# A change to a kernel

A Trainium2 kernel in raw Bass. Each change is traced through the code before it is run; then its result is given, and at the end why.

## The inputs

From the reference program:

~~~python
D_MODEL = 1024
BATCH = 1
SEQ = 512
DEPTH = 1
DEC_BATCH = 1
DEC_SEQ = 64
PAST_LEN = 256
CHUNK = 64
HEAD_DIM = 64
A_HEADS = 8
A_KV_HEADS = 2
A_GROUP = A_HEADS // A_KV_HEADS
WINDOW = 128
WIN_CHUNKS = WINDOW // CHUNK
B_HEADS = 8
FOX_BLOCK = 128
ROPE_THETA = 10000.0
ATTN_SCALE = HEAD_DIM ** -0.5
A_Q = A_HEADS * HEAD_DIM
A_KV = A_KV_HEADS * HEAD_DIM
B_W = B_HEADS * HEAD_DIM
IN_COLS = A_Q + 2 * A_KV + 3 * B_W + B_HEADS + 2 * D_MODEL
PEER_HEADS = 8
N_SUBKEYS = 128
N_EXPERTS = N_SUBKEYS * N_SUBKEYS
PEER_TOPK = 16
PEER_KEY_DIM = 256
PEER_HALF = PEER_KEY_DIM // 2
PEER_BLOCK = 128
RMS_EPS = 1e-6
FGATE_BIAS_INIT = 3.0
kernel_name = 'hybrid_swa_fox_peer_stream_step'
_drawn_inputs = setup_inputs
def setup_inputs(seed: int = 0) -> dict:
    key = jax.random.key(seed)
    ks = jax.random.split(key, 20)
    f32 = jnp.float32
    def nrm(k, shape, scale):
        return jax.random.normal(k, shape, f32) * scale
    swa_rows = min(WINDOW, PAST_LEN)
    return {
        'x_prompt': nrm(ks[0], (BATCH, SEQ, D_MODEL), 1.0),
        'x_sample': nrm(ks[1], (DEC_BATCH, DEC_SEQ, D_MODEL), 1.0),
        'cache_swa_k': nrm(ks[2], (DEPTH, DEC_BATCH, swa_rows, A_KV_HEADS, HEAD_DIM), 1.0),
        'cache_swa_v': nrm(ks[3], (DEPTH, DEC_BATCH, swa_rows, A_KV_HEADS, HEAD_DIM), 1.0),
        'cache_fox_k': nrm(ks[4], (DEPTH, DEC_BATCH, PAST_LEN, B_HEADS, HEAD_DIM), 1.0),
        'cache_fox_v': nrm(ks[5], (DEPTH, DEC_BATCH, PAST_LEN, B_HEADS, HEAD_DIM), 1.0),
        'cache_fox_logf': jax.nn.log_sigmoid(FGATE_BIAS_INIT + nrm(ks[6], (DEPTH, DEC_BATCH, PAST_LEN, B_HEADS), 0.5)),
        'g_mix': 1.0 + nrm(ks[7], (DEPTH, D_MODEL), 0.02),
        'w_in': nrm(ks[8], (DEPTH, D_MODEL, IN_COLS), D_MODEL ** -0.5),
        'b_fgate': FGATE_BIAS_INIT + nrm(ks[9], (DEPTH, B_HEADS), 0.1),
        'sinks': nrm(ks[10], (DEPTH, A_HEADS), 0.5),
        'w_a_out': nrm(ks[11], (DEPTH, A_Q, D_MODEL), A_Q ** -0.5),
        'w_b_out': nrm(ks[12], (DEPTH, B_W, D_MODEL), B_W ** -0.5),
        'w_out': nrm(ks[13], (DEPTH, D_MODEL, D_MODEL), D_MODEL ** -0.5),
        'g_ffn': 1.0 + nrm(ks[14], (DEPTH, D_MODEL), 0.02),
        'w_pq': nrm(ks[15], (DEPTH, D_MODEL, PEER_HEADS * PEER_KEY_DIM), D_MODEL ** -0.5),
        'peer_sub_keys': nrm(ks[16], (DEPTH, PEER_HEADS, 2, N_SUBKEYS, PEER_HALF), PEER_HALF ** -0.5),
        'peer_u': nrm(ks[17], (DEPTH, N_EXPERTS, D_MODEL), D_MODEL ** -0.5),
        'peer_v': nrm(ks[18], (DEPTH, N_EXPERTS, D_MODEL), 0.2),
        'g_final': 1.0 + nrm(ks[19], (D_MODEL,), 0.02),
    }
def setup_inputs(seed=0):
    import zlib
    import numpy as np
    out = dict(_drawn_inputs(seed))
    spreads = {}
    factors = {'cache_fox_logf': 44.352, 'g_mix': 2.846, 'sinks': 64.0, 'g_ffn': 11.28, 'g_final': 7.998}
    for name, (base, spread) in spreads.items():
        noise = np.random.default_rng([zlib.crc32(name.encode()), seed]).standard_normal(out[name].shape)
        drawn = base * np.exp(spread * noise) if base else spread * noise
        out[name] = __import__('jax').numpy.asarray(drawn.astype(out[name].dtype))
    for name, factor in factors.items():
        out[name] = (out[name] * factor).astype(out[name].dtype)
    return out
~~~

## The kernel

This version passes the check below. Parts that the changes do not touch are left out, as marked.

~~~python
from contextlib import ExitStack
import numpy as np
import concourse.bass as bass
from concourse import mybir
ALU = mybir.AluOpType
ACT = mybir.ActivationFunctionType
AX_X = mybir.AxisListType.X
F32 = mybir.dt.float32
U32 = mybir.dt.uint32
P = 128
D = 1024
KC = D // P
SEQ, DEC, PAST = 512, 64, 256
HD = 64
HEADS = 8
KV = 2
GRP = HEADS // KV
WINDOW = 128
SCALE = HD ** -0.5
EPS = 1e-6
MASKED = -1e30
REPLACED = -3e38
TILES = 5
ROWS = [P, P, P, P, DEC]
PART = {"A": (0, 1), "B": (2, 3, 4)}
TOKENS = {"A": 256, "B": 320}
TOPK = 16
NSUB = 128
GROUP = TOPK
RING = 8
DIAGS = 4
GROUPS_A = 2 * HEADS
GROUPS = GROUPS_A + 2 * HEADS + HEADS // 2
UNROLLED = 24
RATE_A, RATE_B = 1.75, 1.26
ATTENTION_COST, SELECT_COST = 1.0, 0.75
PROJ = [("qa", 0), ("qa", 1), ("kv", 0), ("qb", 0), ("qb", 1), ("kb", 0), ("kb", 1), ("vb", 0), ("vb", 1)]
PC = 256
STAGED = ("qa", "kv", "qb", "kb")
VECTOR_SLOTS = (3, 7, 11, 15)
STAGES = 4
BANKS = 4
TRI = 896
C_IDENT, C_CAUSAL, C_FOLD, C_COS, C_SIN, C_IOTA, C_END = 0, 128, 256, 512, 672, 832, 848
def part_of(t):
    return "A" if t in PART["A"] else "B"
def column_of(t):
    return P * (t - PART[part_of(t)][0])
def group_place(g):
    if g < GROUPS_A:
        return g % 2, g // 2
    n = g - GROUPS_A
    return (2 + n // HEADS, n % HEADS) if n < 2 * HEADS else (4, 2 * (n - 2 * HEADS))
def slots_of_pe(g):
    return [j for j in range(GROUP) if g >= GROUPS_A or j not in VECTOR_SLOTS]
def pe_before(g):
    n = len(VECTOR_SLOTS)
    if isinstance(g, int) and g < GROUPS_A:
        return g * (GROUP - n)
    return g * GROUP - GROUPS_A * n
def branches(part):
    return [(t, br) for t in PART[part] for br in ("swa", "fox")]
def units(part):
    return [(t, br, h) for t, br in branches(part) for h in range(HEADS)]
def branch_number(t, br):
    return 2 * t + (br == "fox")
def unit_number(t, br, h):
    return branch_number(t, br) * HEADS + h
def attention_items(part):
    n = len(units(part))
    out = []
    for v in range(n + 2):
        out.append((("att", part, v), 1.0))
        if v >= 9 and (v - 9) % 8 == 0:
            out.append((("ytr",) + branches(part)[(v - 9) // 8], 1.0))
    return out
def merge_items(part):
    n = TOKENS[part]
    us = n * 4 / 2400
    out = [(("gate", part, m, w), us * (KC if w < 2 else KC // 2)) for m in range(KC) for w in (0, 2, 1, 3)]
    for q in range(4):
        for t in PART[part]:
            out.append((("wout", part, q, t), KC * 256 * 4 / 2400))
            if q == 3:
                out.append((("norm", 5 + t), 2.0))
    return out
def project_items(part):
    out, waiting = [], None
    for n, (c, half) in enumerate(PROJ):
        for t in PART[part]:
            out.append((("proj", n, t), KC * PC * 4 / 2400))
            if waiting:
                out.append((("tr",) + waiting, 0.5))
            last = half == 1 or c == "kv"
            waiting = (c, t) if last and c in STAGED else None
    return out
def select_items(g):
    return [("score", g), ("halves", g), ("sums", g), ("places", g), ("weights", g)]
def plan():
    before = [("norm", 0), ("norm", 1)]
    inserted = {4: [("norm", 2)], 8: [("norm", 3)], 11: [("norm", 4)], 14: [("forget", t) for t in range(TILES)],
                17: [("logf",)]}
    for n, (item, _) in enumerate(project_items("A")):
        before.append(item)
        before += inserted.get(n, [])
    before.append(("cumulate",))
    before += [i for i, _ in attention_items("A")]
    before += [i for i, _ in merge_items("A")]
    before += [("query", "A", 0, 0), ("query", "A", 0, 1)]
    before += select_items(0) + select_items(1)
    rest = project_items("B") + [(i, ATTENTION_COST) for i, _ in attention_items("B")] + merge_items("B")
    for h in range(HEADS):
        rest += [(("query", "B", h, p), KC * TOKENS["B"] * 4 / 2400) for p in range(2)]
        for g in (GROUPS_A + h, GROUPS_A + HEADS + h):
            rest += [(i, SELECT_COST) for i in select_items(g)]
        if h % 2 == 0:
            rest.append((("even", h // 2), 0.4))
        else:
            rest += [(i, SELECT_COST) for i in select_items(GROUPS_A + 2 * HEADS + h // 2)]
    slots = {}
    budget = 0.0
    for s in range(UNROLLED):
        for j in range(2, GROUP):
            here = slots.setdefault((s, j), [])
            if j < 4 and s % 2 == 0 and s // 2 + 1 < HEADS:
                here.append(("query", "A", s // 2 + 1, j - 2))
                budget -= KC * TOKENS["A"] * 4 / 2400
            if 5 <= j < 15 and j % 2 and s + 2 < GROUPS_A:
                here.append(select_items(s + 2)[(j - 5) // 2])
            if s in (18, 19) and j == 4:
                here.append(("norm", 10 + s - 18))
            budget = min(budget + (RATE_A if s <= GROUPS_A else RATE_B), 3.0)
            while budget > 0 and rest:
                if rest[0][0][0] == "score" and (s, j) <= (GROUPS_A - 3, 13):
                    break
                item, cost = rest.pop(0)
                here.append(item)
                budget -= cost
    slots.setdefault((UNROLLED - 1, GROUP - 1), []).extend(i for i, _ in rest)
    return before, slots
# ... lines 141 to 151 left out
        _, part, v = item
        us = units(part)
# ... lines 154 to 158 left out
        if 0 <= v - 2 < len(us):
            out.append(("values",) + us[v - 2])
        return out
    return []
def weight_piece(item):
    if item[0] == "gate":
        return ("merge", item[1], 2 * item[2] + item[3] % 2)
    if item[0] == "wout":
        return ("wout", item[1], item[2])
    if item[0] == "query":
        return ("query", item[1], item[2])
    if item[0] == "proj":
        return ("proj", part_of(item[2]), item[1])
    return None
def layer(nc, x_prompt, x_sample, w_proj, w_forget, w_merge, w_out, w_pq, sub_keys,
# ... lines 174 to 176 left out
    before, slots = plan()
# ... lines 178 to 183 left out
    for item in order:
# ... lines 185 to 187 left out
    for item in order:
# ... lines 189 to 200 left out
    with ExitStack() as ctx:
        def sb(name, shape, dt=F32):
            return ctx.enter_context(nc.sbuf_tensor(name, shape, dt))
        def sem(name):
            return ctx.enter_context(nc.semaphore(name))
        qx = sb("qx", [P, 5120])
# ... lines 207 to 210 left out
        hT = {"A": sb("hT_A", [P, KC, 256]), "B": sb("hT_B", [P, KC, 320])}
# ... lines 212 to 216 left out
        h2 = {"A": sb("h2_A", [P, 2, D]), "B": kk[:, 0:3072].rearrange("p (t d) -> p t d", d=D)}
# ... lines 218 to 222 left out
        mixed = shared[:].rearrange("p (k n) -> p k n", k=KC)
# ... lines 224 to 243 left out
        picked = sb("picked", [P, 2, TOPK])
        small = sb("small", [P, 4])
        experts = sb("experts", [P, GROUPS * GROUP], U32)
        gates = sb("gates", [P, GROUPS * GROUP])
        work = sb("work", [P, 1536])
        probs, probsT, y_rows = work[:, 0:512], work[:, 512:1024], work[:, 1024:1536]
        gate_sig = work[:, 0:640].rearrange("p (w n) -> p w n", w=2)
        gate_tmp = work[:, 640:1280].rearrange("p (w n) -> p w n", w=2)
        const = sb("const", [P, C_END])
        ident = const[:, C_IDENT:C_IDENT + P]
        causal = const[:, C_CAUSAL:C_CAUSAL + P]
        fold = const[:, C_FOLD:C_FOLD + 2 * P].rearrange("p (w n) -> p w n", w=2)
        cos = const[:, C_COS:C_COS + 160].rearrange("p (t n) -> p t n", t=TILES)
        sin = const[:, C_SIN:C_SIN + 160].rearrange("p (t n) -> p t n", t=TILES)
# ... lines 258 to 262 left out
        sink = sb("sink", [P, HEADS])
        neg_sink = sb("neg_sink", [P, HEADS])
        raw_f = sb("raw_f", [P, TILES, HEADS])
        f_tmp = sb("f_tmp", [P, 6, TILES * HEADS])
        logf = sb("logf", [P, TILES, HEADS])
# ... lines 268 to 284 left out
        bank = [ctx.enter_context(nc.psum_tensor(f"bank{i}", [P, 512], F32)) for i in range(BANKS)]
        summed = [[ctx.enter_context(nc.psum_tensor(f"summed{a}{b}", [P, 512], F32)) for b in range(2)]
# ... lines 287 to 291 left out
        cache_loaded = sem("cache_loaded")
# ... lines 293 to 305 left out
        mixed_ready = sem("mixed_ready")
# ... lines 307 to 324 left out
        def bank_of(job):
            return bank[jobs[job] % BANKS]
        def full(eng, job):
            n = jobs[job]
            eng.wait_ge(bank_full[n % BANKS], n // BANKS + 1)
        def used(eng, job):
            n = jobs[job]
            eng.wait_ge(bank_used[n % BANKS], n // BANKS + 1)
        def release(job):
            return bank_used[jobs[job] % BANKS]
        def piece_ap(w):
            return w_ring[:, pieces[w] % 2, :]
        def x_of(t):
            return x_part[part_of(t)][:, t - PART[part_of(t)][0], :]
        def h2_of(t):
            return h2[part_of(t)][:, t - PART[part_of(t)][0], :]
        def key_span(t, br):
            if br == "swa":
                if t == 4:
                    return kaT_s, 0, [(P, cache_va[:, :]), (DEC, va[0:DEC, 4, :])]
                first = max(t - 1, 0)
                return kaT, P * first, [(P, va[:, i, :]) for i in range(first, t + 1)]
            if t == 4:
                return kbT_s, 0, [(P, cache_vb[:, 0, :]), (P, cache_vb[:, 1, :]), (DEC, vb[0:DEC, 4, :])]
            return kbT, 0, [(P, vb[:, i, :]) for i in range(t + 1)]
        def group_x(g, offset=None):
            return x_part["B"][:, offset, :] if offset is not None else x_of(group_place(g)[0])
        def group_h(g, offset=None):
            return h2["B"][:, offset, :] if offset is not None else h2_of(group_place(g)[0])
        def stage_stores(c, t):
            return int(c == "kb" or (c == "kv" and t >= 3))
        def stores_of_stage(b, upto=None):
            keys = [k for k, n in staged_number.items() if n % STAGES == b and (upto is None or n < upto)]
            return 16 * sum(stage_stores(*k) for k in keys)
        block = ctx.enter_context(nc.Block())
        @block.sync
        def _(sp):
            def load_x_tmp(t):
                if t >= 2:
                    sp.wait_ge(normed, t - 1)
                src = x_prompt[P * t:P * t + P, :] if t < 4 else x_sample
                sp.dma_start(x_tmp[0:ROWS[t], t % 2, :], src).then_inc(x_tmp_loaded[t % 2], 16)
            by_number = sorted(pieces, key=pieces.get)
            def load_piece(n):
                kind, part, i = by_number[n]
                if n >= 2:
                    full(sp, last_job[by_number[n - 2]])
                src = {"proj": w_proj, "merge": w_merge, "wout": w_out, "query": w_pq}[kind][i]
                sp.dma_start(w_ring[:, n % 2, 0:src.shape[1]], src).then_inc(w_loaded[n % 2], 16)
# ... lines 374 to 383 left out
            load_x_tmp(4)
            sp.dma_start(w_f, w_forget).then_inc(cache_loaded, 16)
            for dst, src in ((bias_f[:], b_fgate.partition_broadcast(P)), (sink[:], sinks.partition_broadcast(P)),
                             (tri, tri_d), (cache_f[:], fox_logf), (kaT_s[:, 0:WINDOW], swa_kT),
                             (kbT_s[:, :, 0:PAST], fox_kT), (cache_va[:], swa_v), (cache_vb[:], fox_v)):
                sp.dma_start(dst, src).then_inc(cache_loaded, 16)
            for dst, src in ((s_swa_k, swa_k), (s_swa_v, swa_v)):
                sp.dma_start(dst[0:WINDOW - DEC, :], src[DEC:WINDOW, :]).then_inc(outputs_stored, 16)
            for n, w in enumerate(by_number):
                kind, part, i = w
# ... lines 394 to 396 left out
                if n == len(PROJ):
                    sp.dma_start(keysT[:], sub_keys).then_inc(keys_loaded, 16)
                    sp.wait_ge(normed, 5)
                    sp.dma_start(g_row[:], g_ffn.partition_broadcast(P)).then_inc(g_loaded, 16)
                former, part = by_number[n - 1][0:2]
                if former == "merge" and by_number[n - 1][2] == 2 * KC - 1:
                    full(sp, ("gate", part, KC - 1, 3))
                    for t in PART[part]:
                        if t < 4:
                            sp.dma_start(x_of(t), x_prompt[P * t:P * t + P, :]).then_inc(x_loaded, 16)
                        else:
                            for half in range(2):
                                sp.dma_start(x_of(t)[DEC * half:DEC * half + DEC, :], x_sample).then_inc(x_loaded, 16)
                if w == ("query", "B", 0):
                    sp.wait_ge(normed, 10)
                    sp.dma_start(g_row[:], g_final.partition_broadcast(P)).then_inc(g_loaded, 16)
            for t in range(TILES):
                sp.wait_ge(normed, 11 + t)
                dst = y_prompt[P * t:P * t + P, :] if t < 4 else y_sample
                sp.dma_start(dst, h2_of(t)[0:ROWS[t], :]).then_inc(y_stored, 16)
            sp.wait_ge(y_stored, 16 * TILES)
        @block.gpsimd
        def _(pool):
            def copy_indices(g, dst, number, looped=False):
                nc.gpsimd.tensor_copy(dst, experts[:, bass.ds(g * GROUP, GROUP)]).then_inc(idx_copied, 1)
                pool.wait_ge(idx_copied, number)
                if looped:
                    pool.sem_inc(paced, 1)
            def gather(table, ring, landed, idx, j, looped):
                if looped:
                    pool.sem_inc(paced, 1)
                nc.gpsimd.indirect_dma_start(
                    ring[:, j % RING, :], None, table,
                    bass.IndirectOffsetOnAxis(idx[:, j:j + 1], 0)).then_inc(landed[j % RING], 16)
            def gather_u(g, par, j, looped=False):
                pool.wait_ge(u_free, g * GROUP + (j + 1))
                gather(peer_u, u_ring, u_landed, idx_u[:, par, :], j, looped)
            def gather_v(g, par, j, looped=False):
                if looped:
                    pool.wait_ge(v_free, pe_before(g) + (j + 1 - RING))
                elif g * GROUP + j >= RING:
                    g0, j0 = divmod(g * GROUP + j - RING, GROUP)
                    if j0 in slots_of_pe(g0):
                        pool.wait_ge(v_free, pe_before(g0) + slots_of_pe(g0).index(j0) + 1)
                    else:
                        pool.wait_ge(v_taken, len(VECTOR_SLOTS) * g0 + VECTOR_SLOTS.index(j0) + 1)
                gather(peer_v, v_ring, v_landed, idx_v[:, par, :], j, looped)
# ... lines 444 to 466 left out
        def _(pe):
            def take_bank(job):
                n = jobs[job]
                if n >= BANKS:
                    pe.wait_ge(bank_used[n % BANKS], n // BANKS)
                return bank_of(job)
            def done(ins, job):
                ins.then_inc(bank_full[jobs[job] % BANKS], 1)
            def front(item):
# ... lines 476 to 543 left out
                elif kind == "ytr":
                    _, t, br = item
                    pe.wait_ge(y_ready, branch_number(t, br) + 1)
                    ps = take_bank(item)
                    for b in range(4):
                        mm = nc.tensor.transpose(ps[:, P * b:P * b + ROWS[t]], y_rows[0:ROWS[t], P * b:P * b + P],
                                                 ident[0:ROWS[t], 0:ROWS[t]])
                    done(mm, item)
                elif kind == "gate":
                    _, part, m, w4 = item
                    n = TOKENS[part]
                    if m == 0 and w4 == 0:
                        for t, br in branches(part):
                            used(pe, ("ytr", t, br))
                    ps = take_bank(item)
                    piece = piece_ap(w)
                    if w4 < 2:
                        wv = piece[:, 0:KC * P].rearrange("p (k n) -> p k n", k=KC)
                        for k in range(KC):
                            mm = nc.tensor.matmul(ps[:, 0:n], wv[:, k, :], hT[part][:, k, :],
# ... lines 564 to 566 left out
                        for k in range(4):
                            mm = nc.tensor.matmul(ps[:, 0:n], wv[:, k, :], qT[part][:, 4 * (w4 - 2) + k, :],
                                                  start=(k == 0), stop=(k == 3))
                    done(mm, item)
                elif kind == "wout":
                    _, part, q, t = item
                    pe.wait_ge(mixed_ready, KC if part == "A" else 3 * KC)
                    ps = take_bank(item)
                    wv = piece_ap(w).rearrange("p (k n) -> p k n", k=KC)
                    for k in range(KC):
                        mm = nc.tensor.matmul(ps[:, 0:256], mixed[:, k, column_of(t):column_of(t) + P], wv[:, k, :],
                                              start=(k == 0), stop=(k == KC - 1))
                    done(mm, item)
# ... lines 580 to 599 left out
                elif kind == "score":
                    t, h = group_place(item[1])
                    h += t == 4
                    if item[1] == 0:
                        pe.wait_ge(keys_loaded, 16)
                    used(pe, ("query", part_of(t), h, 1))
                    ps = take_bank(item)
# ... lines 607 to 611 left out
            def attention(item):
                _, part, v = item
                us = units(part)
                if v < len(us):
                    t, br, h = us[v]
                    r, c = ROWS[t], column_of(t)
                    kT, first, blocks = key_span(t, br)
                    n = sum(b[0] for b in blocks)
                    if v == 0:
                        for pt in PART[part]:
                            for cc in STAGED:
                                used(pe, ("tr", cc, pt))
                            for piece in (7, 8):
                                used(pe, ("proj", piece, pt))
                        used(pe, ("cumulate", 1))
                    job = ("scores", t, br, h)
                    ps = take_bank(job)
                    if br == "swa":
                        lo = HD * (h // GRP)
                        mm = nc.tensor.matmul(ps[0:r, 0:n], qT[part][lo:lo + HD, h % GRP, c:c + r],
                                              kT[lo:lo + HD, first:first + n], start=True, stop=True)
                    else:
                        lo = HD * (h % 2)
                        nc.tensor.matmul(ps[0:r, 0:n], qT[part][lo:lo + HD, 4 + h // 2, c:c + r],
                                         kT[lo:lo + HD, h // 2, 0:n], start=True, stop=False)
                        fs = negF_s if t == 4 else negF
                        mm = nc.tensor.matmul(ps[0:r, 0:n], ident[0:HEADS, h:h + 1].broadcast_to([HEADS, r]),
                                              fs[:, 0:n], start=False, stop=True)
                    done(mm, job)
                if 0 <= v - 1 < len(us):
                    t, br, h = us[v - 1]
                    r = ROWS[t]
                    job = ("pt", t, br, h)
                    used(pe, ("scores", t, br, h))
                    ps = take_bank(job)
                    for b, (kn, _v) in enumerate(key_span(t, br)[2]):
                        mm = nc.tensor.transpose(ps[0:kn, P * b:P * b + r], probs[0:r, P * b:P * b + kn],
                                                 ident[0:r, 0:r])
                    done(mm, job)
                if 0 <= v - 2 < len(us):
                    t, br, h = us[v - 2]
                    r = ROWS[t]
                    job = ("values", t, br, h)
                    used(pe, ("pt", t, br, h))
                    ps = take_bank(job)
                    blocks = key_span(t, br)[2]
                    col = HD * (h // GRP if br == "swa" else h)
                    for b, (kn, values) in enumerate(blocks):
                        mm = nc.tensor.matmul(ps[0:r, 0:HD], probsT[0:kn, P * b:P * b + r],
                                              values[:, col:col + HD], start=(b == 0), stop=(b == len(blocks) - 1))
                    done(mm, job)
# ... lines 663 to 692 left out
        def _(act):
            def copy_out(job, dst, src, scale=1.0):
                nc.scalar.activation(dst, src, ACT.Copy, scale=scale).then_inc(release(job), 1)
            def front(item):
# ... lines 697 to 761 left out
                elif kind == "logf":
# ... lines 763 to 766 left out
                    act.wait_ge(logf_step, 5)
                    act.dma_start(p_logf.rearrange("(t p) h -> p t h", p=P), logf[:, 0:4, :]).then_inc(
                        outputs_stored, 16)
                    act.dma_start(s_logf, logf[0:DEC, 4, :]).then_inc(outputs_stored, 16)
                elif kind == "att":
                    _, part, v = item
                    us = units(part)
                    if v < len(us):
                        t, br, h = us[v]
                        r = ROWS[t]
                        b = branch_number(t, br)
                        n = sum(x[0] for x in key_span(t, br)[2])
                        job = ("scores", t, br, h)
                        act.wait_ge(rowmax_ready, unit_number(t, br, h) + 1)
# ... lines 781 to 785 left out
                        nc.scalar.activation(probs[0:r, 0:n], bank_of(job)[0:r, 0:n], ACT.Exp, bias=bias,
                                             accum_out=lsum[0:r, b % 2, h:h + 1]).then_inc(release(job), 1)
                    if 0 <= v - 1 < len(us):
                        t, br, h = us[v - 1]
# ... lines 790 to 808 left out
                    src = bank_of(item)[:].rearrange("p (b n) -> p b n", b=4)[:, :, 0:ROWS[t]]
                    copy_out(item, qT[part_of(t)][:, first:first + 4, column_of(t):column_of(t) + ROWS[t]], src)
                elif kind == "gate" and item[3] < 2:
                    _, part, m, w4 = item
                    n = TOKENS[part]
                    full(act, item)
                    if m > 0:
                        used(act, ("gate", part, m - 1, w4 + 2))
                    nc.scalar.activation(gate_sig[:, w4, 0:n], bank_of(item)[:, 0:n], ACT.Sigmoid).then_inc(
                        release(item), 1)
                elif kind == "query":
                    _, part, h, p2 = item
                    full(act, item)
                    if part == "B":
                        dst = q_even[:, p2, :] if h % 2 == 0 else q_odd[:, p2, DEC:P]
# ... lines 824 to 845 left out
            def gelu(g, par):
                act.wait_ge(u_free, g * GROUP + (RING + GROUP))
                nc.scalar.activation(gelu_sb[:, par, :], dots_sb[:, par, :], ACT.Gelu).then_inc(gelu_ready, 1)
            def diagonal(g, par, n, fold_of):
                if n == 0:
                    act.wait_ge(weights_ready, g + 1)
                if not isinstance(g, int) or pe_before(g) + n >= DIAGS:
                    act.wait_ge(v_free, pe_before(g) + (n + 1 - DIAGS))
                if not isinstance(g, int):
                    act.sem_inc(paced_scalar, 1)
                j = slots_of_pe(g)[n] if isinstance(g, int) else n
                nc.scalar.activation(diag[:, n % DIAGS, :], fold[:, fold_of, :], ACT.Copy,
                                     scale=weights_sb[:, par, j:j + 1]).then_inc(diag_ready, 1)
# ... lines 859 to 886 left out
        def _(dve):
            chain = [0]
            def step(ins):
                chain[0] += 1
                ins.then_inc(vector_chain, 1)
                return chain[0]
            def behind(n):
                dve.wait_ge(vector_chain, n)
            def front(item):
# ... lines 896 to 915 left out
                elif kind == "forget":
                    t = item[1]
                    full(dve, item)
                    nc.vector.tensor_copy(raw_f[0:ROWS[t], t, :], bank_of(item)[0:ROWS[t], 0:HEADS]).then_inc(
                        release(item), 1)
                elif kind == "logf":
                    z, na, e, u, ln, w = (f_tmp[:, i, :] for i in range(6))
                    z3 = z.rearrange("p (t h) -> p t h", t=TILES)
                    dve.wait_ge(cache_loaded, 16 * 9)
                    used(dve, ("forget", TILES - 1))
                    behind(step(nc.vector.tensor_tensor(z3, raw_f[:], bias_f[:].unsqueeze(1).broadcast_to(
                        [P, TILES, HEADS]), ALU.add)))
                    nc.vector.scalar_tensor_tensor(na, z, -1.0, z, ALU.mult, ALU.min).then_inc(logf_step, 1)
                    dve.wait_ge(logf_step, 2)
                    nc.vector.tensor_scalar(u, e, 1.0, None, ALU.add).then_inc(logf_step, 1)
                    dve.wait_ge(logf_step, 4)
                    behind(step(nc.vector.tensor_scalar(w, u, 1.0, None, ALU.is_equal)))
                    step(nc.vector.tensor_tensor(ln, ln, w, ALU.add))
                    behind(step(nc.vector.scalar_tensor_tensor(w, u, -1.0, w, ALU.add, ALU.add)))
                    behind(step(nc.vector.reciprocal(u, w)))
                    behind(step(nc.vector.tensor_tensor(ln, ln, u, ALU.mult)))
                    behind(step(nc.vector.tensor_tensor(ln, ln, e, ALU.mult)))
                    nc.vector.scalar_tensor_tensor(logf[:].rearrange("p t h -> p (t h)"), z, 0.0, ln,
                                                   ALU.min, ALU.subtract).then_inc(logf_step, 1)
                    behind(step(nc.vector.tensor_scalar(neg_sink[:], sink[:], -1.0, None, ALU.mult)))
                elif kind == "cumulate":
                    for i, dst in ((0, negF), (1, negF_s)):
                        job = ("cumulate", i)
                        full(dve, job)
                        nc.vector.tensor_scalar(dst[:], bank_of(job)[0:HEADS, 0:dst.shape[1]], -1.0, None,
                                                ALU.mult).then_inc(release(job), 1)
                elif kind == "att":
                    attention(item)
                elif kind == "ytr":
# ... lines 950 to 957 left out
                    yv = y_rows[0:r, :].rearrange("p (h d) -> p h d", h=HEADS)
                    nc.vector.tensor_tensor(yv, yv, rinv[0:r, :].unsqueeze(2).broadcast_to([r, HEADS, HD]),
                                            ALU.mult).then_inc(y_ready, 1)
                elif kind == "gate" and item[3] >= 2:
                    _, part, m, w4 = item
                    n = TOKENS[part]
                    ready = m if part == "A" else KC + 2 * m
                    full(dve, item)
                    if m == 0 and w4 == 2:
                        upto = len(STAGED) * (2 if part == "A" else TILES)
                        for b in range(STAGES):
                            if stores_of_stage(b, upto):
                                dve.wait_ge(stage_stored[b], stores_of_stage(b, upto))
                    used(dve, ("gate", part, m, w4 - 2))
                    if w4 == 2 and ready:
                        dve.wait_ge(mixed_ready, ready)
                    nc.vector.tensor_tensor(gate_tmp[:, w4 - 2, 0:n], bank_of(item)[:, 0:n],
                                            gate_sig[:, w4 - 2, 0:n], ALU.mult).then_inc(release(item), 1)
                    if w4 == 3:
                        used(dve, item)
                        nc.vector.tensor_tensor(mixed[:, m, 0:n], gate_tmp[:, 0, 0:n], gate_tmp[:, 1, 0:n],
                                                ALU.add).then_inc(mixed_ready, 1)
                        if part == "B":
                            nc.vector.tensor_tensor(mixed[:, m, 320:384], gate_tmp[:, 0, 256:320],
                                                    gate_tmp[:, 1, 256:320], ALU.add).then_inc(mixed_ready, 1)
                elif kind == "wout":
                    _, part, q, t = item
                    full(dve, item)
                    dve.wait_ge(x_loaded, 16 * (2 if part == "A" else 6))
                    xv = x_of(t)[:, 256 * q:256 * q + 256]
                    nc.vector.tensor_tensor(xv, xv, bank_of(item)[:, 0:256], ALU.add).then_inc(release(item), 1)
                elif kind in ("halves", "sums", "places", "weights"):
                    select(kind, item[1])
            def project(item):
# ... lines 992 to 1005 left out
                if c in ("qb", "kb"):
                    nc.vector.tensor_copy(dst[:, PC * half:PC * half + PC], ps[0:r, 0:PC]).then_inc(release(item), 1)
                    return
                heads = GRP if c == "qa" else KV
# ... lines 1010 to 1014 left out
                def table(a):
                    return a[0:r, t, :].unsqueeze(1).broadcast_to([r, 2 * heads, HD // 2])
                def halves(a):
                    return a[0:r, 0:w].rearrange("p (a b) -> p a b", b=HD // 2)
                nc.vector.tensor_tensor(halves(rope_c), halves(ps), table(cos), ALU.mult)
                nc.vector.tensor_tensor(halves(rope_s), halves(ps), table(sin), ALU.mult).then_inc(release(item), 1)
                used(dve, item)
                cv, sv = (a[0:r, 0:w].rearrange("p (i d) -> p i d", d=HD) for a in (rope_c, rope_s))
# ... lines 1023 to 1026 left out
                lo, hi = slice(0, HD // 2), slice(HD // 2, HD)
                nc.vector.tensor_tensor(out[:, :, lo], cv[:, :, lo], sv[:, :, hi], ALU.subtract)
                nc.vector.tensor_tensor(out[:, :, hi], cv[:, :, hi], sv[:, :, lo], ALU.add).then_inc(roped, 1)
            def attention(item):
                _, part, v = item
                us = units(part)
                if v < len(us):
                    t, br, h = us[v]
                    r = ROWS[t]
                    b = branch_number(t, br) % 2
                    n = sum(x[0] for x in key_span(t, br)[2])
                    job = ("scores", t, br, h)
                    ps = bank_of(job)
                    dst = negm[0:r, b, h:h + 1]
                    full(dve, job)
                    if br == "swa":
                        if t == 0:
                            behind(step(nc.vector.memset(ps[0:HD, HD:P], MASKED)))
                        elif t < 4:
                            step(nc.vector.memset(ps[0:HD, 3 * HD:4 * HD], MASKED))
                            behind(step(nc.vector.memset(ps[HD:P, 0:HD], MASKED)))
                        behind(step(nc.vector.tensor_reduce(dst, ps[0:r, 0:n], AX_X, ALU.max, negate=True)))
                        nc.vector.tensor_tensor(dst, dst, neg_sink[0:r, h:h + 1], ALU.min).then_inc(rowmax_ready, 1)
                    else:
                        last = ps[0:r, n - r:n]
                        behind(step(nc.vector.tensor_tensor(last, last, causal[0:r, 0:r], ALU.add)))
                        nc.vector.tensor_reduce(dst, ps[0:r, 0:n], AX_X, ALU.max, negate=True).then_inc(
                            rowmax_ready, 1)
                if 0 <= v - 2 < len(us):
                    t, br, h = us[v - 2]
                    r = ROWS[t]
                    job = ("values", t, br, h)
                    full(dve, job)
                    if h == 0 and v - 2 > 0:
                        full(dve, ("ytr",) + us[v - 3][0:2])
                    nc.vector.tensor_copy(y_rows[0:r, HD * h:HD * h + HD], bank_of(job)[0:r, 0:HD]).then_inc(
                        release(job), 1)
# ... lines 1064 to 1120 left out
            def dot(g, par, j, h_rows):
                dve.wait_ge(u_landed[j % RING], g * (2 * 16) + 16 * (j // RING + 1))
                u = u_ring[:, j % RING, :]
                nc.vector.scalar_tensor_tensor(u, u, 1.0, h_rows, ALU.mult, ALU.mult,
                                               accum_out=dots_sb[:, par, j:j + 1]).then_inc(u_free, 1)
            def weigh(g, par):
                dve.wait_ge(gelu_ready, g + 1)
                nc.vector.tensor_tensor(weights_sb[:, par, :], gelu_sb[:, par, :],
                                        gates[:, bass.ds(g * GROUP, GROUP)], ALU.mult).then_inc(weights_ready, 1)
            def collect(g, par, rows):
                dve.wait_ge(v_free, pe_before(g + 1))
                dve.wait_ge(collected, g + 2)
                if isinstance(g, int) and g <= GROUPS_A:
                    early = len([j for j in VECTOR_SLOTS if j < 8]) if g + 1 < GROUPS_A else 0
                    dve.wait_ge(v_taken, len(VECTOR_SLOTS) * min(g + 1, GROUPS_A) + early)
                for c in range(2):
                    o = rows[:, 512 * c:512 * c + 512]
                    ins = nc.vector.tensor_tensor(o, o, summed[par][c][:], ALU.add)
                ins.then_inc(collected, 1)
            def add_rows(g, j, rows):
                n = len(VECTOR_SLOTS) * g + VECTOR_SLOTS.index(j)
                dve.wait_ge(weights_ready, g + 1)
                dve.wait_ge(v_landed[j % RING], g * (2 * 16) + 16 * (j // RING + 1))
                dve.wait_ge(collected, 2 + (g - 1 if j <= 8 and g else g))
                if n:
                    dve.wait_ge(v_taken, n)
                nc.vector.scalar_tensor_tensor(rows, v_ring[:, j % RING, :], weights_sb[:, g % 2, j:j + 1], rows,
                                               ALU.mult, ALU.add).then_inc(v_taken, 1)
# ... lines 1149 to 1198 left out
def kernel(x_prompt, x_sample, cache_swa_k, cache_swa_v, cache_fox_k, cache_fox_v, cache_fox_logf, g_mix, w_in,
# ... lines 1200 to 1202 left out
    def rows_in(w, k=KC):
        return np.asarray(w).reshape(k, P, -1).transpose(1, 0, 2)
    w = rows_in(w_in[0])
    c, d, e = 2304, 2312, 3336
    def cut(array, n):
        s = array.reshape(P, array.shape[1], -1, n).transpose(2, 0, 1, 3)
        return s.reshape(s.shape[0], P, -1)
    merge = [np.concatenate([cut(gate, P), cut(rows_in(out[0], 4), P)], 2)
             for gate, out in ((w[:, :, d:e], w_a_out), (w[:, :, e:], w_b_out))]
    const, tri = constants()
    arrays = {
        "x_prompt": np.asarray(x_prompt)[0], "x_sample": np.asarray(x_sample)[0],
        "w_proj": cut(w[:, :, 0:c], PC), "w_forget": w[:, :, c:d],
        "w_merge": np.stack(merge, 1).reshape(2 * KC, P, -1),
        "w_out": cut(rows_in(w_out[0]), 256), "w_pq": cut(rows_in(w_pq[0]), 256),
        "sub_keys": np.asarray(peer_sub_keys)[0].transpose(3, 0, 1, 2).reshape(P, 2 * HEADS, NSUB),
        "g_mix": np.asarray(g_mix)[0], "g_ffn": np.asarray(g_ffn)[0], "g_final": np.asarray(g_final),
        "b_fgate": np.asarray(b_fgate)[0], "sinks": np.asarray(sinks)[0],
        "swa_kT": np.asarray(cache_swa_k)[0, 0].reshape(WINDOW, P).T,
        "swa_k": np.asarray(cache_swa_k)[0, 0].reshape(WINDOW, P),
# ... lines 1223 to 1232 left out
    args = [nc.dram_tensor(k, v.shape, mybir.dt.from_np(v.dtype), kind="ExternalInput").ap()
            for k, v in arrays.items()]
    args += [nc.dram_tensor(f"out_{i}", s, F32, kind="ExternalOutput").ap() for i, s in enumerate(outs)]
# ... lines 1236 to 1242 left out
~~~

## The check

Each version is built for the chip and then run in the instruction-level simulator with its race detector on. The run must end, and the outputs must be finite and agree with the reference within bounds. A version can fail by a data race, a semaphore race, a deadlock, NaN or inf, wrong values, a read of memory that it has not written, or a refusal by the build. The simulator fills memory that was never written with NaN and refuses most reads of bytes that still belong to an earlier tile.

## Change 1, to the kernel above

~~~diff
--- before.py
+++ after.py
@@ -59,25 +59,27 @@
         return g * (GROUP - n)
     return g * GROUP - GROUPS_A * n
 def branches(part):
-    return [(t, br) for t in PART[part] for br in ("swa", "fox")]
+    return [(t, br) for br in ("swa", "fox") for t in PART[part]]
 def units(part):
     return [(t, br, h) for t, br in branches(part) for h in range(HEADS)]
 def branch_number(t, br):
-    return 2 * t + (br == "fox")
+    return (branches("A") + branches("B")).index((t, br))
 def unit_number(t, br, h):
     return branch_number(t, br) * HEADS + h
 def attention_items(part):
     n = len(units(part))
+    out = ([], [], [])
+    for v in range(n + 2):
+        here = out[0 if v < n // 2 else 1 if v < n // 2 + 2 else 2]
+        here.append((("att", part, v), ATTENTION_COST))
+        if v >= 9 and (v - 9) % 8 == 0:
+            here.append((("ytr",) + branches(part)[(v - 9) // 8], 1.0))
+    return out
+def gate_items(part, b):
+    us = TOKENS[part] * 4 / 2400
+    return [(("gate", part, m, w), us * (KC if w < 2 else KC // 2)) for m in range(KC) for w in (b, b + 2)]
+def output_items(part):
     out = []
-    for v in range(n + 2):
-        out.append((("att", part, v), 1.0))
-        if v >= 9 and (v - 9) % 8 == 0:
-            out.append((("ytr",) + branches(part)[(v - 9) // 8], 1.0))
-    return out
-def merge_items(part):
-    n = TOKENS[part]
-    us = n * 4 / 2400
-    out = [(("gate", part, m, w), us * (KC if w < 2 else KC // 2)) for m in range(KC) for w in (0, 2, 1, 3)]
     for q in range(4):
         for t in PART[part]:
             out.append((("wout", part, q, t), KC * 256 * 4 / 2400))
@@ -85,30 +87,44 @@
                 out.append((("norm", 5 + t), 2.0))
     return out
 def project_items(part):
+    once = {4: [("norm", 2)], 8: [("norm", 3)], 11: [("norm", 4)], 14: [("forget", t) for t in range(TILES)],
+            17: [("logf",)], 20: [("cumulate",)]} if part == "A" else {}
     out, waiting = [], None
     for n, (c, half) in enumerate(PROJ):
         for t in PART[part]:
             out.append((("proj", n, t), KC * PC * 4 / 2400))
             if waiting:
                 out.append((("tr",) + waiting, 0.5))
+                if waiting == ("kv", PART[part][-1]):
+                    first = len(out)
             last = half == 1 or c == "kv"
             waiting = (c, t) if last and c in STAGED else None
+    early, late = out[:first], out[first:]
+    for n, items in sorted(once.items(), reverse=True):
+        where = early if n < first else late
+        at = n + 1 if n < first else n + 1 - first
+        where[at:at] = [(i, 0.5) for i in items]
+    return early, late
+def interleave(a, b):
+    out, n = [], 0
+    for k, item in enumerate(a):
+        out.append(item)
+        while n < len(b) * (k + 1) // len(a):
+            out.append(b[n])
+            n += 1
     return out
+def front_items(part):
+    early, late = project_items(part)
+    window, change, forget = attention_items(part)
+    return (early + interleave(late, window) + change + interleave(gate_items(part, 0), forget) +
+            gate_items(part, 1) + output_items(part))
 def select_items(g):
     return [("score", g), ("halves", g), ("sums", g), ("places", g), ("weights", g)]
 def plan():
-    before = [("norm", 0), ("norm", 1)]
-    inserted = {4: [("norm", 2)], 8: [("norm", 3)], 11: [("norm", 4)], 14: [("forget", t) for t in range(TILES)],
-                17: [("logf",)]}
-    for n, (item, _) in enumerate(project_items("A")):
-        before.append(item)
-        before += inserted.get(n, [])
-    before.append(("cumulate",))
-    before += [i for i, _ in attention_items("A")]
-    before += [i for i, _ in merge_items("A")]
+    before = [("norm", 0), ("norm", 1)] + [i for i, _ in front_items("A")]
     before += [("query", "A", 0, 0), ("query", "A", 0, 1)]
     before += select_items(0) + select_items(1)
-    rest = project_items("B") + [(i, ATTENTION_COST) for i, _ in attention_items("B")] + merge_items("B")
+    rest = front_items("B")
     for h in range(HEADS):
         rest += [(("query", "B", h, p), KC * TOKENS["B"] * 4 / 2400) for p in range(2)]
         for g in (GROUPS_A + h, GROUPS_A + HEADS + h):
@@ -162,7 +178,7 @@
     return []
 def weight_piece(item):
     if item[0] == "gate":
-        return ("merge", item[1], 2 * item[2] + item[3] % 2)
+        return ("merge", item[1], KC * (item[3] % 2) + item[2])
     if item[0] == "wout":
         return ("wout", item[1], item[2])
     if item[0] == "query":
@@ -247,8 +263,8 @@
         gates = sb("gates", [P, GROUPS * GROUP])
         work = sb("work", [P, 1536])
         probs, probsT, y_rows = work[:, 0:512], work[:, 512:1024], work[:, 1024:1536]
-        gate_sig = work[:, 0:640].rearrange("p (w n) -> p w n", w=2)
-        gate_tmp = work[:, 640:1280].rearrange("p (w n) -> p w n", w=2)
+        gate_tmp = work[:, 0:TOKENS["B"]]
+        gate_sig = qx[:, 4608:4608 + TOKENS["B"]]
         const = sb("const", [P, C_END])
         ident = const[:, C_IDENT:C_IDENT + P]
         causal = const[:, C_CAUSAL:C_CAUSAL + P]
@@ -400,7 +416,7 @@
                     sp.dma_start(g_row[:], g_ffn.partition_broadcast(P)).then_inc(g_loaded, 16)
                 former, part = by_number[n - 1][0:2]
                 if former == "merge" and by_number[n - 1][2] == 2 * KC - 1:
-                    full(sp, ("gate", part, KC - 1, 3))
+                    used(sp, ("gate", part, KC - 1, 3))
                     for t in PART[part]:
                         if t < 4:
                             sp.dma_start(x_of(t), x_prompt[P * t:P * t + P, :]).then_inc(x_loaded, 16)
@@ -552,9 +568,9 @@
                 elif kind == "gate":
                     _, part, m, w4 = item
                     n = TOKENS[part]
-                    if m == 0 and w4 == 0:
-                        for t, br in branches(part):
-                            used(pe, ("ytr", t, br))
+                    if m == 0 and w4 >= 2:
+                        for t in PART[part]:
+                            used(pe, ("ytr", t, ("swa", "fox")[w4 - 2]))
                     ps = take_bank(item)
                     piece = piece_ap(w)
                     if w4 < 2:
@@ -570,7 +586,7 @@
                     done(mm, item)
                 elif kind == "wout":
                     _, part, q, t = item
-                    pe.wait_ge(mixed_ready, KC if part == "A" else 3 * KC)
+                    pe.wait_ge(mixed_ready, KC if part == "A" else 4 * KC)
                     ps = take_bank(item)
                     wv = piece_ap(w).rearrange("p (k n) -> p k n", k=KC)
                     for k in range(KC):
@@ -619,7 +635,11 @@
                     n = sum(b[0] for b in blocks)
                     if v == 0:
                         for pt in PART[part]:
-                            for cc in STAGED:
+                            for cc in ("qa", "kv"):
+                                used(pe, ("tr", cc, pt))
+                    if v == len(us) // 2:
+                        for pt in PART[part]:
+                            for cc in ("qb", "kb"):
                                 used(pe, ("tr", cc, pt))
                             for piece in (7, 8):
                                 used(pe, ("proj", piece, pt))
@@ -771,6 +791,8 @@
                 elif kind == "att":
                     _, part, v = item
                     us = units(part)
+                    if part == "A" and v == 0:
+                        act.wait_ge(cache_loaded, 16 * 9)
                     if v < len(us):
                         t, br, h = us[v]
                         r = ROWS[t]
@@ -812,9 +834,10 @@
                     _, part, m, w4 = item
                     n = TOKENS[part]
                     full(act, item)
-                    if m > 0:
-                        used(act, ("gate", part, m - 1, w4 + 2))
-                    nc.scalar.activation(gate_sig[:, w4, 0:n], bank_of(item)[:, 0:n], ACT.Sigmoid).then_inc(
+                    if m > 0 or w4 == 1:
+                        former = (m - 1, w4 + 2) if m else (KC - 1, 2)
+                        used(act, ("gate", part) + former)
+                    nc.scalar.activation(gate_sig[:, 0:n], bank_of(item)[:, 0:n], ACT.Sigmoid).then_inc(
                         release(item), 1)
                 elif kind == "query":
                     _, part, h, p2 = item
@@ -937,7 +960,6 @@
                     behind(step(nc.vector.tensor_tensor(ln, ln, e, ALU.mult)))
                     nc.vector.scalar_tensor_tensor(logf[:].rearrange("p t h -> p (t h)"), z, 0.0, ln,
                                                    ALU.min, ALU.subtract).then_inc(logf_step, 1)
-                    behind(step(nc.vector.tensor_scalar(neg_sink[:], sink[:], -1.0, None, ALU.mult)))
                 elif kind == "cumulate":
                     for i, dst in ((0, negF), (1, negF_s)):
                         job = ("cumulate", i)
@@ -961,7 +983,6 @@
                 elif kind == "gate" and item[3] >= 2:
                     _, part, m, w4 = item
                     n = TOKENS[part]
-                    ready = m if part == "A" else KC + 2 * m
                     full(dve, item)
                     if m == 0 and w4 == 2:
                         upto = len(STAGED) * (2 if part == "A" else TILES)
@@ -969,17 +990,25 @@
                             if stores_of_stage(b, upto):
                                 dve.wait_ge(stage_stored[b], stores_of_stage(b, upto))
                     used(dve, ("gate", part, m, w4 - 2))
-                    if w4 == 2 and ready:
-                        dve.wait_ge(mixed_ready, ready)
-                    nc.vector.tensor_tensor(gate_tmp[:, w4 - 2, 0:n], bank_of(item)[:, 0:n],
-                                            gate_sig[:, w4 - 2, 0:n], ALU.mult).then_inc(release(item), 1)
-                    if w4 == 3:
+                    ps = bank_of(item)
+                    if w4 == 2:
+                        if part == "B":
+                            nc.vector.tensor_tensor(mixed[:, m, 320:384], ps[:, 256:320], gate_sig[:, 256:320],
+                                                    ALU.mult).then_inc(mixed_ready, 1)
+                        nc.vector.tensor_tensor(mixed[:, m, 0:n], ps[:, 0:n], gate_sig[:, 0:n],
+                                                ALU.mult).then_inc(release(item), 1)
+                    else:
+                        ready = m if part == "A" else 2 * KC + 2 * m
+                        if ready:
+                            dve.wait_ge(mixed_ready, ready)
+                        nc.vector.tensor_tensor(gate_tmp[:, 0:n], ps[:, 0:n], gate_sig[:, 0:n],
+                                                ALU.mult).then_inc(release(item), 1)
                         used(dve, item)
-                        nc.vector.tensor_tensor(mixed[:, m, 0:n], gate_tmp[:, 0, 0:n], gate_tmp[:, 1, 0:n],
+                        if part == "B":
+                            nc.vector.tensor_tensor(mixed[:, m, 320:384], mixed[:, m, 320:384], gate_tmp[:, 256:320],
+                                                    ALU.add).then_inc(mixed_ready, 1)
+                        nc.vector.tensor_tensor(mixed[:, m, 0:n], mixed[:, m, 0:n], gate_tmp[:, 0:n],
                                                 ALU.add).then_inc(mixed_ready, 1)
-                        if part == "B":
-                            nc.vector.tensor_tensor(mixed[:, m, 320:384], gate_tmp[:, 0, 256:320],
-                                                    gate_tmp[:, 1, 256:320], ALU.add).then_inc(mixed_ready, 1)
                 elif kind == "wout":
                     _, part, q, t = item
                     full(dve, item)
@@ -1030,6 +1059,9 @@
             def attention(item):
                 _, part, v = item
                 us = units(part)
+                if part == "A" and v == 0:
+                    dve.wait_ge(cache_loaded, 16 * 9)
+                    behind(step(nc.vector.tensor_scalar(neg_sink[:], sink[:], -1.0, None, ALU.mult)))
                 if v < len(us):
                     t, br, h = us[v]
                     r = ROWS[t]
@@ -1213,7 +1245,7 @@
     arrays = {
         "x_prompt": np.asarray(x_prompt)[0], "x_sample": np.asarray(x_sample)[0],
         "w_proj": cut(w[:, :, 0:c], PC), "w_forget": w[:, :, c:d],
-        "w_merge": np.stack(merge, 1).reshape(2 * KC, P, -1),
+        "w_merge": np.concatenate(merge),
         "w_out": cut(rows_in(w_out[0]), 256), "w_pq": cut(rows_in(w_pq[0]), 256),
         "sub_keys": np.asarray(peer_sub_keys)[0].transpose(3, 0, 1, 2).reshape(P, 2 * HEADS, NSUB),
         "g_mix": np.asarray(g_mix)[0], "g_ffn": np.asarray(g_ffn)[0], "g_final": np.asarray(g_final),
~~~

### Trace

1. Hunks in order.
 - `branches` puts all swa branches of a part before the fox ones. `branch_number` becomes an index in that order.
 - `attention_items` returns window, change and forget lists. `gate_items` and `output_items` replace `merge_items`.
 - `project_items` is cut after the last kv transpose. `interleave` and `front_items` mix late projections with window attention, and swa gates with fox attention.
 - `weight_piece` and `w_merge` are renumbered together.
 - `gate_tmp` becomes work[0:320] and `gate_sig` becomes qx[4608:4928].
 - SP waits `used` instead of `full` before loading x.
 - PE waits for ytr per branch kind, for `mixed_ready` 4*KC in B, and has its attention waits split between v == 0 and v == half.
 - ACT gains a cache wait and new gate_sig waits.
 - DVE makes neg_sink at attention A v=0 and accumulates gates through `mixed`.

2. Branch numbers. A: swa0, swa1, fox0, fox1 = 0..3. B: swa2, 3, 4 = 4..6, then fox = 7..9. The units run in the same order, so `rowmax_ready` reaches unit_number+1 exactly at each unit, and `y_ready` reaches branch_number+1 at each ytr. The parity b % 2 still alternates between neighbouring branches, so the two halves of `negm` and `lsum` still alternate. DVE and ACT both take parity from `branch_number` in the printed lines.

3. Attention lists. For A, n=32: v 0..15 go to window, 16 and 17 to change, 18..33 to forget. The ytr items follow v=9, 17, 25, 33. For B, n=48: window ends at 23, and change holds 24, 25 with the ytr of swa4. Every swa ytr thus precedes the first gate, and `full(dve, ("ytr",) + us[v - 3][0:2])` at v=10 or 18 names an item issued before it.

4. Projection cut. Items of A: 0 to 10 end with tr kv1, so first=11. Norm 2 goes after item 4 and norm 3 after 8, both in early. Norm 4, the forgets, logf and cumulate go after 11, 14, 17, 20, at late positions 1, 4, 7, 10, inserted in reverse so the positions hold. `interleave` at its last k drains all of b. So all late work is issued before v=16, where PE waits `used` for qb, kb, pieces 7 and 8, and `("cumulate", 1)`. These are the inputs of the fox attention.

5. Do swa scores at v=0 have their inputs? They read qT slots 0..3 and kaT, covered by `used(pe, ("tr", cc, pt))` for qa and kv. The rows va are written in project, which is partly left out. The old waits also named only tr for kv. The sinks need the cache: w_f plus eight loads make 9, and DVE waits `cache_loaded, 16 * 9` before neg_sink, closing the same-engine read with `behind`. ACT has the same wait. SP reaches those loads after normed 3, which needs norm 2, in early. No cycle.

6. Late projections beside attention: could they overwrite live bytes? Rope touches only qa and kv, in early. The qb and kb stages are transposed into qT slots 4..7 and kbT, which swa does not read. Norm 4 comes at late index 1; 23 late items against 17 window items put att v=0 just after it. The place of `tri` is left out: if it lay in work, exp would overwrite it before cumulate. No printed line places it there, so this stays residual risk.

7. Does mixed overlap anything fox needs? DVE writes mixed during fox attention. The cached keys and values, kbT, vb and negF are also needed by B after A's mixed was written in the passing order, so an alias over mixed would already have broken them. Stage bytes are guarded by the `stage_stored` wait at m=0, w4=2, after every stage of the part; tr reads precede the gate on PE.

8. gate_sig place. x parts are 2048 and 3072 columns, which sum to qx's 5120; qT sizes 2048 and 2560 leave 4608 free if the left-out views follow that split. The move from `full` to `used` on gate (7,3) makes SP's x load follow DVE's last read of gate_sig, and that gate's matmul has also read qT. ACT overwrites gate_sig only after `used` of (m-1, w4+2), or of (7,2) at w4=1, m=0. B's first write has no direct wait, but A's wout on PE waited `mixed_ready` 8, later than the last read, and ACT waits full of a later PE job.

9. gate_tmp lies over probs. It is written at w4=3 only, after all fox attention; that matmul followed `used(pe, ("ytr", t, "fox"))`, so the transposes of probs and their exps are finished. Between m values, `ready` = m or 16+2m protects it.

10. mixed counts. A: one increment per w4=3, total 8. B: w4=2 adds 8, giving 16=2*KC, and w4=3 adds 2 each, giving 32=4*KC. At B m=0 ready=16, at m=7 ready=30. All are reachable from earlier DVE instructions. The w4=3 add reads mixed[0:n] written at w4=2 by an instruction that increments the bank. ACT's waits on each (m-1,2) and on (7,2), then DVE's `used(dve, ("gate", part, m, w4 - 2))` for w4=3, carry that completion back. gate_tmp's write is followed by `used(dve, item)`. The B columns 320:384 are covered by `ready`. The two-PSUM-read pair puts release on the later instruction. Each add has at most one PSUM input.

11. B wout on tile 4 reads columns 256:384: 256:320 and 320:384 are both filled, the second from ps and gate_sig 256:320, as a duplicate of the sample rows. The values match the old sum.

12. Weights. Piece KC*(w%2)+m: branch 0 pieces 0..7, branch 1 pieces 8..15, equal to `np.concatenate(merge)`. The last is still 15 = 2*KC-1, whose last gate is (7,3). Gate (m,w) and (m,w+2) share a piece.

13. Could a ring of two weight pieces deadlock? A trouble would be two new pieces between two uses of one. Query A uses slots j=2 and 3; the first takes 3.41 from a budget near or below 0 and 1.75 comes back, so nothing of rest falls between. Inside a B piece, three projections and their attention items take roughly 14 us, about 8 slots, while queries come every 28 or so slots. At most one foreign piece enters. Closed. Total costs of rest are unchanged, so B's selection is not pushed later.

14. Banks. PE, ACT and DVE walk one item order, and each `used` wait of PE inside att and gate names a job issued before it, while ytr waits `y_ready`, which DVE raises after an earlier values job, so round robin over four banks makes progress. For A, SP's `used` wait comes at the first wout piece, and needs only earlier gates.

15. Weighing. No printed line yields a fault. The riskiest new access is gate_sig in qx, closed by `used(sp, ("gate", part, KC - 1, 3))` and ACT's former-gate wait. Left over are aliases in unprinted lines, tri above all; a failure would most likely be a data race. The forecast is a pass.

Verdict before the run: it passes the check (chance of passing: 77 in 100).

### Result

The version passed the check.

## Why change 1 passed

A near version read memory that it had not written, or went out of bounds:

~~~text
RuntimeError: Attempt to read data for sbuf tensor neg_sink (id: 45) accessed memory that's uninitialized
~~~

From that version to this one:

~~~diff
--- before.py
+++ after.py
@@ -792,4 +792,6 @@
                     _, part, v = item
                     us = units(part)
+                    if part == "A" and v == 0:
+                        act.wait_ge(cache_loaded, 16 * 9)
                     if v < len(us):
                         t, br, h = us[v]
@@ -959,5 +961,4 @@
                     nc.vector.scalar_tensor_tensor(logf[:].rearrange("p t h -> p (t h)"), z, 0.0, ln,
                                                    ALU.min, ALU.subtract).then_inc(logf_step, 1)
-                    behind(step(nc.vector.tensor_scalar(neg_sink[:], sink[:], -1.0, None, ALU.mult)))
                 elif kind == "cumulate":
                     for i, dst in ((0, negF), (1, negF_s)):
@@ -1059,4 +1060,7 @@
                 _, part, v = item
                 us = units(part)
+                if part == "A" and v == 0:
+                    dve.wait_ge(cache_loaded, 16 * 9)
+                    behind(step(nc.vector.tensor_scalar(neg_sink[:], sink[:], -1.0, None, ALU.mult)))
                 if v < len(us):
                     t, br, h = us[v]
~~~

The new order puts window attention among the late projections. For part A, `interleave` spreads 17 window items over 23 late items, so `("att", "A", 0)` comes just after late index 1, `("norm", 4)`. `("logf",)` sits at late index 13. The first swa unit runs `nc.vector.tensor_tensor(dst, dst, neg_sink[0:r, h:h + 1], ALU.min)`, so a `neg_sink` still made in the `logf` branch would be written well after its first read. In the old kernel all projections, `logf` and `cumulate` preceded attention, and that order protected the read.

The near version kept the write in `logf`. Its message names `neg_sink` as uninitialized, which is that read. The passing version makes `neg_sink` at attention v=0, behind `dve.wait_ge(cache_loaded, 16 * 9)`, which covers the DMA of `sink` (9 loads of 16), and `behind(step(...))` orders the write before the Vector reads. ACT gets the same cache wait, since it can no longer rely on `logf` having come first. What ACT's wait alone prevents was not run.

The rule comes from the code and the message: a byte must be written before its first read in the new issue order. The Trainium skill's Vector engine page adds that a Vector read right after a Vector write can be stale, and that a semaphore or another intervening op removes this; here `behind` supplies the semaphore.

The trace in hindsight. The forecast was right. Step 5 decided it: it named the nine cache loads, the DVE wait, the `behind` and ACT's twin wait. It did not say that `logf` now comes after attention v=0, though the positions in steps 4 and 6 give it. The recounts hold: first=11, 23 late and 17 window items, `mixed_ready` 8, 16 and 32, and qT ending at 4608. Steps 6, 7 and 8 rested on left-out views of `tri`, `shared` and `qx`. The pass shows no clash there in the simulator; it settles nothing about the chip. The rough slot estimate in step 13 ends the same way: no deadlock occurred.

To carry over. When a reordering moves a consumer ahead of a stage it used to follow, list every small constant that this stage also produced, and check that its write and the DMA wait behind it moved ahead of the first read.
